# Residual rows of layer 0 loaded one column slice at a time, with the DVE waiting per slice

A Trainium2 kernel in raw Bass, reviewed for correctness before it was run.

## The reference

~~~python
import math
import jax, jax.numpy as jnp
from jax import lax
import numpy as np
D_MODEL = 2048
BATCH = 1
SEQ = 256
DEPTH = 2
GRID_W = 64
CTX_LEN = 256
N_MIXERS = 2
EPS = 1e-6
GLA_HEADS = 4
GLA_KEY_DIM = D_MODEL // 2
GLA_VAL_DIM = D_MODEL
GLA_DK = GLA_KEY_DIM // GLA_HEADS
GLA_DV = GLA_VAL_DIM // GLA_HEADS
GLA_GATE_RANK = 16
GLA_GATE_NORM = 16.0
GLA_CHUNK = 64
GLA_IN_DIM = 2 * GLA_KEY_DIM + 2 * GLA_VAL_DIM
DIFF_HEAD_DIM = 128
DIFF_HEADS = D_MODEL // (2 * DIFF_HEAD_DIM)
DIFF_VAL_DIM = 2 * DIFF_HEAD_DIM
DIFF_WIDTH = DIFF_HEADS * DIFF_VAL_DIM
DIFF_IN_DIM = 4 * DIFF_WIDTH
Q_BLOCK = 128
ROPE_BASE = 10000.0
kernel_name = "hybrid_gla_diffattn_prefix_dit"
def rmsnorm(x, w):
    xf = x.astype(jnp.float32)
    y = xf * lax.rsqrt(jnp.mean(xf * xf, axis=-1, keepdims=True) + EPS)
    return (y * w.astype(jnp.float32)).astype(x.dtype)
def adaln(cond, w, b):
    m = jax.nn.silu(cond) @ w + b
    return jnp.split(m, 3, axis=-1)
def axial_rope_tables(n_tokens):
    rows_n = n_tokens // GRID_W
    row = jnp.repeat(jnp.arange(rows_n), GRID_W).astype(jnp.float32)
    col = jnp.tile(jnp.arange(GRID_W), rows_n).astype(jnp.float32)
    half = DIFF_HEAD_DIM // 2
    inv_freq = ROPE_BASE ** (-jnp.arange(0, half, 2, dtype=jnp.float32) / half)
    ang_r = row[:, None] * inv_freq
    ang_c = col[:, None] * inv_freq
    ang = jnp.concatenate([ang_r, ang_r, ang_c, ang_c], axis=-1)
    return jnp.cos(ang), jnp.sin(ang)
def apply_axial_rope(t, cos, sin):
    q4 = DIFF_HEAD_DIM // 4
    x1, x2, x3, x4 = t[..., :q4], t[..., q4:2 * q4], t[..., 2 * q4:3 * q4], t[..., 3 * q4:]
    rot = jnp.concatenate([-x2, x1, -x4, x3], axis=-1)
    cb = cos[None, :, None, None, :]
    sb = sin[None, :, None, None, :]
    return (t * cb + rot * sb).astype(t.dtype)
def gla_scan(q, k, v, log_a, s0):
    b_, t_, h_, _ = q.shape
    dv = v.shape[-1]
    n = t_ // GLA_CHUNK
    def chunks(t):
        return t.astype(jnp.float32).reshape(b_, n, GLA_CHUNK, h_, t.shape[-1]).transpose(1, 0, 3, 2, 4)
    lower = jnp.tril(jnp.ones((GLA_CHUNK, GLA_CHUNK), dtype=bool))
    def step(S, inp):
        qc, kc, vc, ac = inp
        bcum = jnp.cumsum(ac, axis=-2)
        o_inter = jnp.einsum('bhid,bhde->bhie', qc * jnp.exp(bcum), S)
        rel = bcum[:, :, :, None, :] - bcum[:, :, None, :, :]
        decay = jnp.exp(jnp.where(lower[:, :, None], rel, -jnp.inf))
        scores = jnp.einsum('bhid,bhjd,bhijd->bhij', qc, kc, decay)
        o_intra = jnp.einsum('bhij,bhje->bhie', scores, vc)
        b_last = bcum[:, :, -1:, :]
        S_new = jnp.exp(b_last[:, :, 0, :])[..., None] * S + jnp.einsum(
            'bhjd,bhje->bhde', kc * jnp.exp(b_last - bcum), vc)
        return S_new, o_inter + o_intra
    s_fin, o = lax.scan(step, s0, (chunks(q), chunks(k), chunks(v), chunks(log_a)))
    o = o.transpose(1, 0, 3, 2, 4).reshape(b_, t_, h_, dv)
    return o, s_fin
def gla_bidir(q, k, v, la_f, la_b, s0_f, s0_b):
    o_f, s_f = gla_scan(q, k, v, la_f, s0_f)
    fl = lambda t: jnp.flip(t, axis=1)
    o_b, s_b = gla_scan(fl(q), fl(k), fl(v), fl(la_b), s0_b)
    return o_f + fl(o_b), s_f, s_b
def gla_mixer(h, hc, w_in, gate_a1, gate_a2, gate_b, gn_w, w_out, need_ctx):
    def project(t):
        bt, tt = t.shape[:2]
        p = t @ w_in
        q, k, v, g = jnp.split(p, [GLA_KEY_DIM, 2 * GLA_KEY_DIM, 2 * GLA_KEY_DIM + GLA_VAL_DIM], axis=-1)
        q = q.reshape(bt, tt, GLA_HEADS, GLA_DK) * (GLA_DK ** -0.5)
        k = k.reshape(bt, tt, GLA_HEADS, GLA_DK)
        v = v.reshape(bt, tt, GLA_HEADS, GLA_DV)
        tf = t.astype(jnp.float32)
        las = [(jax.nn.log_sigmoid((tf @ gate_a1[d]) @ gate_a2[d] + gate_b[d]) / GLA_GATE_NORM
                ).reshape(bt, tt, GLA_HEADS, GLA_DK) for d in range(2)]
        return q, k, v, g, las[0], las[1]
    def finish(o, g):
        bt, tt = o.shape[:2]
        o = rmsnorm(o, gn_w).reshape(bt, tt, GLA_VAL_DIM).astype(g.dtype)
        return (o * jax.nn.silu(g)) @ w_out
    b_ = h.shape[0]
    zeros = jnp.zeros((b_, GLA_HEADS, GLA_DK, GLA_DV), jnp.float32)
    qc, kc, vc, gc, lafc, labc = project(hc)
    o_c, s_f, s_b = gla_bidir(qc, kc, vc, lafc, labc, zeros, zeros)
    q, k, v, g, laf, lab = project(h)
    o, _, _ = gla_bidir(q, k, v, laf, lab, s_f, s_b)
    y = finish(o, g)
    yc = finish(o_c, gc) if need_ctx else None
    return y, yc
def diff_attend(qb, k_all, v_all, lam):
    s = jnp.einsum('bqhmd,bkhmd->bhmqk', qb, k_all) * (DIFF_HEAD_DIM ** -0.5)
    p = jax.nn.softmax(s, axis=-1)
    a = p[:, :, 0] - lam * p[:, :, 1]
    return jnp.einsum('bhqk,bkhe->bqhe', a, v_all)
def diff_mixer(h, hc, w_in, qn_w, kn_w, lam_v, subln_w, w_out, lambda_init, cos, sin, need_ctx):
    def project(t):
        bt, tt = t.shape[:2]
        q, k, v, g = jnp.split(t @ w_in, 4, axis=-1)
        q = rmsnorm(q.reshape(bt, tt, DIFF_HEADS, 2, DIFF_HEAD_DIM), qn_w)
        k = rmsnorm(k.reshape(bt, tt, DIFF_HEADS, 2, DIFF_HEAD_DIM), kn_w)
        v = v.reshape(bt, tt, DIFF_HEADS, DIFF_VAL_DIM)
        return q, k, v, g
    lv = lam_v.astype(jnp.float32)
    lam = jnp.exp(jnp.sum(lv[0] * lv[1])) - jnp.exp(jnp.sum(lv[2] * lv[3])) + lambda_init
    q, k, v, g = project(h)
    q = apply_axial_rope(q, cos, sin)
    k = apply_axial_rope(k, cos, sin)
    qc, kc, vc, gc = project(hc)
    f32 = jnp.float32
    k_all = jnp.concatenate([k, kc], axis=1).astype(f32)
    v_all = jnp.concatenate([v, vc], axis=1).astype(f32)
    b_, s_ = h.shape[:2]
    nblk = s_ // Q_BLOCK
    q_blocks = q.astype(f32).reshape(b_, nblk, Q_BLOCK, DIFF_HEADS, 2, DIFF_HEAD_DIM).transpose(1, 0, 2, 3, 4, 5)
    o = lax.map(lambda qb: diff_attend(qb, k_all, v_all, lam), q_blocks)
    o = o.transpose(1, 0, 2, 3, 4).reshape(b_, s_, DIFF_HEADS, DIFF_VAL_DIM)
    def finish(o, g):
        bt, tt = o.shape[:2]
        o = (rmsnorm(o, subln_w) * (1.0 - lambda_init)).reshape(bt, tt, DIFF_WIDTH).astype(g.dtype)
        return (o * jax.nn.silu(g)) @ w_out
    y = finish(o, g)
    yc = None
    if need_ctx:
        o_c = diff_attend(qc.astype(f32), kc.astype(f32), vc.astype(f32), lam)
        yc = finish(o_c, gc)
    return y, yc
def setup_inputs(seed: int = 0) -> dict:
    key = jax.random.key(seed)
    ks = jax.random.split(key, 24)
    n_a = (DEPTH + N_MIXERS - 1) // N_MIXERS
    n_b = DEPTH // N_MIXERS
    nrm = jax.random.normal
    f32 = jnp.float32
    D = D_MODEL
    return {
        "x": nrm(ks[0], (BATCH, SEQ, D), f32),
        "c": nrm(ks[1], (BATCH, D), f32),
        "ctx": nrm(ks[2], (BATCH, CTX_LEN, D), f32),
        "c_ctx": nrm(ks[3], (D,), f32),
        "norm_w": 1.0 + 0.02 * nrm(ks[4], (DEPTH, D), f32),
        "ada_w": nrm(ks[5], (DEPTH, D, 3 * D), f32) * D ** -0.5,
        "ada_b": 0.02 * nrm(ks[6], (DEPTH, 3 * D), f32),
        "gla_w_in": nrm(ks[7], (n_a, D, GLA_IN_DIM), f32) * D ** -0.5,
        "gla_gate_a1": nrm(ks[8], (n_a, 2, D, GLA_GATE_RANK), f32) * D ** -0.5,
        "gla_gate_a2": nrm(ks[9], (n_a, 2, GLA_GATE_RANK, GLA_KEY_DIM), f32) * GLA_GATE_RANK ** -0.5,
        "gla_gate_b": 0.1 * nrm(ks[10], (n_a, 2, GLA_KEY_DIM), f32),
        "gla_gn_w": 1.0 + 0.02 * nrm(ks[11], (n_a, GLA_DV), f32),
        "gla_w_out": nrm(ks[12], (n_a, GLA_VAL_DIM, D), f32) * GLA_VAL_DIM ** -0.5,
        "diff_w_in": nrm(ks[13], (n_b, D, DIFF_IN_DIM), f32) * D ** -0.5,
        "diff_qn_w": 1.0 + 0.02 * nrm(ks[14], (n_b, 2, DIFF_HEAD_DIM), f32),
        "diff_kn_w": 1.0 + 0.02 * nrm(ks[15], (n_b, 2, DIFF_HEAD_DIM), f32),
        "diff_lam": 0.1 * nrm(ks[16], (n_b, 4, DIFF_HEAD_DIM), f32),
        "diff_subln_w": 1.0 + 0.02 * nrm(ks[17], (n_b, DIFF_VAL_DIM), f32),
        "diff_w_out": nrm(ks[18], (n_b, DIFF_WIDTH, D), f32) * DIFF_WIDTH ** -0.5,
    }
def reference(x, c, ctx, c_ctx, norm_w, ada_w, ada_b,
              gla_w_in, gla_gate_a1, gla_gate_a2, gla_gate_b, gla_gn_w, gla_w_out,
              diff_w_in, diff_qn_w, diff_kn_w, diff_lam, diff_subln_w, diff_w_out):
    cos, sin = axial_rope_tables(x.shape[1])
    for i in range(DEPTH):
        last = i == DEPTH - 1
        j = i // N_MIXERS
        shift, scale, gate = adaln(c, ada_w[i], ada_b[i])
        shift_c, scale_c, gate_c = adaln(c_ctx, ada_w[i], ada_b[i])
        h = rmsnorm(x, norm_w[i]) * (1.0 + scale[:, None]) + shift[:, None]
        hc = rmsnorm(ctx, norm_w[i]) * (1.0 + scale_c) + shift_c
        if i % N_MIXERS == 0:
            y, yc = gla_mixer(h, hc, gla_w_in[j], gla_gate_a1[j], gla_gate_a2[j], gla_gate_b[j],
                              gla_gn_w[j], gla_w_out[j], not last)
        else:
            lambda_init = 0.8 - 0.6 * math.exp(-0.3 * i)
            y, yc = diff_mixer(h, hc, diff_w_in[j], diff_qn_w[j], diff_kn_w[j], diff_lam[j],
                               diff_subln_w[j], diff_w_out[j], lambda_init, cos, sin, not last)
        x = x + gate[:, None] * y
        if not last:
            ctx = ctx + gate_c * yc
    return x
_drawn_inputs = setup_inputs
def setup_inputs(seed=0):
    import zlib
    import numpy as np
    out = dict(_drawn_inputs(seed))
    spreads = {}
    factors = {'norm_w': 3.164,
     'gla_gn_w': 5.721,
     'diff_qn_w': 8.0,
     'diff_kn_w': 8.0,
     'diff_subln_w': 8.0}
    for name, (base, spread) in spreads.items():
        noise = np.random.default_rng([zlib.crc32(name.encode()), seed]).standard_normal(out[name].shape)
        drawn = base * np.exp(spread * noise) if base else spread * noise
        out[name] = __import__('jax').numpy.asarray(drawn.astype(out[name].dtype))
    for name, factor in factors.items():
        out[name] = (out[name] * factor).astype(out[name].dtype)
    return out
~~~

## The kernel before

This version passed the check below.

Parts that the change does not touch are left out, as marked.

~~~python
import math
from contextlib import ExitStack
import numpy as np
import concourse.bass as bass
from concourse import mybir
F32 = mybir.dt.float32
F32R = mybir.dt.float32r
I32 = mybir.dt.int32
ACT = mybir.ActivationFunctionType
ALU = mybir.AluOpType
AX = mybir.AxisListType
P = 128
D = 2048
NT = 4
TOK = NT * P
X0, X1, C0, C1 = range(NT)
NK = D // P
CW = 512
PAIRS = NK // 2
RING = 4
EPS = 1e-6
GRID_W = 64
ROPE_BASE = 10000.0
G_HEADS, G_DK, G_DV, G_RANK = 4, 256, 512, 16
G_NORM = 16.0
HALF = 64
A_HEADS, A_D, A_DV = 8, 128, 256
LAMBDA_INIT = 0.8 - 0.6 * math.exp(-0.3)
OUT0 = 3 * G_HEADS
DIFF = OUT0 + 4
OUT1 = DIFF + 2 * A_HEADS
CHUNKS = OUT1 + 4
QUADS = 32
HALF_COLS = D // 2
HALVES = 8
WEIGHS = HALVES * NK
# ... lines 37 to 68 left out
WEIGH_AT = weigh_table()
SUM_AT = [WEIGH_AT[NK * i + NK - 1] - 2 for i in range(HALVES)]
SUM_OUT = [n + 4 for n in SUM_AT]
COLUMNS_AT = {SUM_AT[3] + 4: 1, SUM_AT[5] + 2: 2}
BY_ACT = (2 * SHIFT1, 2 * SCALE1)
def sum_row(j, cond):
    return 32 * (2 * cond + j % 2) + j // 2
GROUPS = ((0, 4, 0, 8), (4, 4, 8, 16), (8, 4, 16, 24), (12, 2, 24, 28), (14, 2, 28, 32))
STARTS = len(GROUPS)
# ... lines 78 to 89 left out
ACT_TILES = (9, 11, 13, 15)
# ... lines 91 to 108 left out
V_C, V_CCTX, V_NORM, V_GATEB, V_GN, V_LAM, V_SUB, V_ROWS = 0, 16, 32, 64, 80, 84, 88, 90
# ... lines 110 to 117 left out
def build(nc, io, out):
    with ExitStack() as ctx:
        def sb(name, shape, dt=F32):
            return ctx.enter_context(nc.sbuf_tensor(name, shape, dt))
        def sem(name):
            return ctx.enter_context(nc.semaphore(name))
# ... lines 124 to 220 left out
        bank = [ctx.enter_context(nc.psum_tensor(f"bank{i}", [P, CW], F32)) for i in range(8)]
# ... lines 222 to 226 left out
        ada_in = [sem(f"ada_in{i}") for i in range(8)]
        xres_in = sem("xres_in")
        x1t_t, x1T_ok, x1s_ok = sem("x1t_t"), sem("x1T_ok"), sem("x1s_ok")
        rs1_diag, rs1_row_t = sem("rs1_diag"), sem("rs1_row_t")
# ... lines 231 to 278 left out
        gate_dram = nc.dram_tensor("gate_dram", (2, 2, D), F32, kind="Internal").ap()
# ... lines 280 to 303 left out
        CONSTS = 3 * 16 + 5
        @block.sync
        def _(sp):
# ... lines 307 to 309 left out
            def startup_quad(n):
# ... lines 311 to 319 left out
                first, count, begin, _ = GROUPS[group_of(n)]
                i, cols = n - begin, slice(first * P, (first + count) * P)
                quad = quad_slot[slot] if count == 4 else quad_slot[slot].rearrange("p j (a n) -> p (j a) n", a=2)
                for k in range(8 // count):
                    sp.dma_start(quad[:, 2 * k:2 * k + 2], aw0[:, 8 // count * i + k, 0:2, cols])\
                        .then_inc(ada_in[slot], 16)
            def modulation_tile(m):
# ... lines 327 to 342 left out
            for t in range(NT):
                src = io["x"][0] if t < C0 else io["ctx"][0]
                sp.dma_start(u[:, t, :], src[(t % 2) * P:(t % 2 + 1) * P, :]).then_inc(x_in[t], 16)
                if t == 1:
                    for dst, src in (
                        (vec1[V_C:V_C + NK], io["c"].rearrange("o (k p) -> (o k) p", p=P)),
                        (vec1[V_CCTX:V_CCTX + NK], io["c_ctx"].rearrange("(k p) -> k p", p=P)),
                        (vec1[V_NORM:V_NORM + 2 * NK], io["norm_w"].rearrange("l (k p) -> (l k) p", p=P)),
                    ):
                        sp.dma_start(dst, src).then_inc(vec_in, 16)
            def load_pair(c, p, parts):
                moves = parts(p)
                sp.wait_ge(w_split, c * PAIRS + (p + 1))
                for dst, src in moves:
                    sp.dma_start(dst, src).then_inc(raw_in[p % RING], 16)
            def side_by_side(w, first, second):
                n = CW // 2
# ... lines 360 to 451 left out
        def _(act):
# ... lines 453 to 470 left out
            def row_squares():
                for t in range(NT):
                    act.wait_ge(x_in[t], 16)
                    act.activation(hi[:, 4 * t:4 * t + 4, :].rearrange("p k n -> p (k n)"), u[:, t, :], ACT.Square,
                                   accum_out=stat[:, 0, t:t + 1])\
                        .then_inc(sq_ok, 1)
            for dst, src in (
                (vec1[V_GATEB:V_GATEB + 16], io["gla_gate_b"].rearrange("o d (k p) -> (o d k) p", p=P)),
                (vec1[V_GN:V_GN + 4], io["gla_gn_w"].rearrange("o (k p) -> (o k) p", p=P)),
# ... lines 480 to 482 left out
            ):
                act.dma_start(dst, src).then_inc(vec_in, 16)
            for dst, src in ((sel[:], io["sel"]), (mask1[:], io["mask1"]), (mask2[:], io["mask2"])):
                act.dma_start(dst, src).then_inc(const_in, 16)
            act.dma_start(work[0:2 * NK, NT * D:NT * D + P * G_RANK],
                          io["gla_gate_a1"][0].rearrange("d (k p) r -> (d k) (p r)", p=P)).then_inc(a1_in, 16)
# ... lines 489 to 520 left out
            for g, (first, count, _, _) in enumerate(GROUPS):
                if count == 4:
                    split(0, first // 2)
                group_rows(g)
                first_highs(g)
                split(0, (first + count) // 2 - 1)
            def decays(h, n):
                b = bcum[:, n, :]
                act.wait_ge(d_ok, h * 4 + (n + 1))
                st.step(act.activation(k2, q2, ACT.Exp, scale=-1.0 / G_NORM))
                act.activation(qh, b, ACT.Exp, scale=1.0 / G_NORM)
                act.activation(kb, kb, ACT.Exp, scale=-1.0 / G_NORM)
                act.activation(q1, q1, ACT.Exp, scale=1.0 / G_NORM)
                act.activation(k1, k1, ACT.Exp, scale=-1.0 / G_NORM)
                last = 0 if n < 2 else P - 1
                act.activation(g_tot[:], b.rearrange("p (t s) -> p t s", s=P)[:, :, last], ACT.Exp,
                               scale=1.0 / G_NORM)
                st.wait()
                act.activation(q2, q2, ACT.Exp, scale=1.0 / G_NORM).then_inc(e_ok, 1)
            def head_columns_out(h):
                for i in range(4):
                    act.wait_ge(ut0_t, 4 * h + i + 1)
                    act.activation(uT0[:, h, i], bank[4 + i % 3][:], ACT.Copy,
                                   scale=cols1[:, V_GN + i:V_GN + i + 1]).then_inc(uT0_ok, 1)
            def high_out0(p):
                for k in (2 * p, 2 * p + 1):
                    act.wait_ge(uT0_ok, k + 1)
                    act.wait_ge(pair_done, (OUT0 - 1) * PAIRS + (p + 1 + RING))
                    act.activation(hi[:, k, :], uT0[:, k // 4, k % 4], ACT.Copy).then_inc(hi_ok, 1)
            def high_last(i):
                act.wait_ge(ut0_t, 12 + i + 1)
                act.activation(hi[:, 12 + i, :], bank[4 + i % 3][:], ACT.Copy,
                               scale=cols1[:, V_GN + i:V_GN + i + 1]).then_inc(hi_ok, 1)
            def gla_head(h, first):
                c = h * 3
                if not first:
                    splits(c, range(4, 8))
                splits(c + 1, range(0, 1))
                if not first:
                    head_columns_out(h - 1)
                splits(c + 1, range(1, 4))
                for n in range(4):
                    act.wait_ge(logit_out, h * 4 + (n + 1))
                    st.step(act.activation(ln_t[:, n], bcum[:, n], ACT.Abs))
                    st.wait()
                    st.step(act.activation(ln_t[:, n], ln_t[:, n], ACT.Exp, scale=-1.0))
                    st.wait()
                    act.activation(ln_t[:, n], ln_t[:, n], ACT.Ln, bias=1.0).then_inc(ln_ok, 1)
                splits(c + 1, range(4, 6))
                decays(h, 0)
                splits(c + 1, range(6, 8))
                splits(c + 2, range(0, 2))
                decays(h, 1)
                splits(c + 2, range(2, 3))
                for t in range(NT):
                    if t == NT - 1:
                        act.wait_ge(pair_done, c * PAIRS + (2 * PAIRS + RING))
                    else:
                        act.wait_ge(acc_ok, h * 9 + (3 + t + 1))
                    act.activation(v_sb[:, t], bank[t][:], ACT.Copy).then_inc(freed[t], 1)
                splits(c + 2, range(3, 5))
                decays(h, 2)
                for t in range(NT):
                    act.wait_ge(freed[t], c + 2)
                act.activation(v_hi, v_sb, ACT.Copy).then_inc(v_hi_ok, 1)
                for p in range(5, 8):
                    split(c + 2, p)
                    if h == G_HEADS - 1:
                        high_out0(p - 5)
                decays(h, 3)
                for p in range(0, 4):
                    if p == 3:
                        for b in range(3):
                            act.wait_ge(at_ok, 3 * h + b + 1)
                            act.activation(at_hi[:, b], at[:, b], ACT.Copy).then_inc(at_hi_ok, 1)
                    split(c + 3, p)
                    if h == G_HEADS - 1 and p < 3:
                        high_out0(p + 3)
                for t in range(NT):
                    if t == NT - 1:
                        act.wait_ge(pair_done, c * PAIRS + (3 * PAIRS + RING))
                    else:
                        act.wait_ge(acc_ok, c * 3 + (6 + t + 1))
                    act.activation(silu_g[:, t], bank[t][:], ACT.Silu).then_inc(freed[t], 1)
                log_and_exp()
                for t in range(NT):
                    act.wait_ge(o_ok, h * 4 + (t + 1))
                    if t > 0:
                        act.wait_ge(sq_ok, h * NT + (NT + t))
                    act.activation(o_sq, bank[4 + t][:], ACT.Square, accum_out=stat[:, 0, t:t + 1])\
                        .then_inc(sq_ok, 1)
                rsqrt(h + 2, NT)
            gla_head(0, True)
            for h in range(1, G_HEADS):
                gla_head(h, False)
            def load_residual():
                act.wait_ge(acts_ok, NK + 12)
                for t in range(NT):
                    src = io["x"][0] if t < C0 else io["ctx"][0]
                    act.dma_start(u[:, t, :], src[(t % 2) * P:(t % 2 + 1) * P, :]).then_inc(xres_in, 16)
            def gates_out(layer, conds):
                for cond in range(conds):
                    for j in range(4):
                        row = sum_row(j, cond)
                        act.dma_start(gate_dram[layer, cond:cond + 1, j * CW:(j + 1) * CW], gate_sums[row:row + 1, :])\
                            .then_inc(gate_out, 16)
            def gate_rows(j):
                act.wait_ge(gate_out, 8 * 16)
                for cond in range(2):
                    act.dma_start(gate_row[:, cond], gate_dram[0, cond, j * CW:(j + 1) * CW].partition_broadcast(P))\
                        .then_inc(gate_in, 16)
            def gate1_rows():
                act.wait_ge(gate_out, 12 * 16)
                act.dma_start(gate1, gate_dram[1, 0].partition_broadcast(P)).then_inc(gate1_in, 16)
            act.wait_ge(half_out, 2)
            gates_out(0, 2)
            split(OUT0, 4)
            act.wait_ge(sq_ok, NT + NT * G_HEADS)
            act.wait_ge(at_split, 3 * G_HEADS)
            gate_rows(0)
            load_residual()
            split(OUT0, 5)
            high_last(0)
            high_last(1)
            split(OUT0, 6)
            high_last(2)
            high_last(3)
            split(OUT0, 7)
            def x1_columns_out(ks):
                for k in ks:
                    act.wait_ge(x1t_t, k + 1)
                    act.activation(x1T[:, k], x1_bank(k)[:], ACT.Copy).then_inc(x1T_ok, 1)
            def high1(k):
                act.wait_ge(x1s_ok, k + 1)
                for m in range(2):
                    x = slice(m * 2 * P, (m + 1) * 2 * P)
                    last = act.activation(hi[:, k, x], x1T[:, k, x], ACT.Identity, bias=mod[:, 2, k, m:m + 1])
                last.then_inc(hi_ok, 1)
            def slice_squares(j):
                for t in range(NT):
                    act.wait_ge(x1_ok, j * NT + t + 1)
                    if (j, t) != (0, 0):
                        act.wait_ge(sq_ok, NT + NT * G_HEADS + j * NT + t)
                    act.activation(x1_junk, u[:, t, j * CW:(j + 1) * CW], ACT.Square,
                                   accum_out=x1_sq[:, t, j:j + 1]).then_inc(sq_ok, 1)
            for j in range(1, 4):
                splits(j + OUT0, range(4))
                slice_squares(j - 1)
                gate_rows(j)
                splits(j + OUT0, range(4, 8))
                x1_columns_out(range(4 * j - 4, 4 * j))
            splits(DIFF, range(2))
            splits(DIFF, range(2, 4))
            slice_squares(3)
            rsqrt(G_HEADS + 2, NT)
            for k in range(NK):
                high1(k)
                if 1 <= k <= 3:
                    x1_columns_out((11 + k,))
                elif k == 4:
                    x1_columns_out((15,))
                if k >= 4 and k % 2 == 0 and k < 12:
                    split(DIFF, k // 2 + 2)
            def softmax(h, parts=range(4)):
                for i in parts:
                    act.wait_ge(max_ok, h * 4 + (i + 1))
                    act.activation(probs[:, i // 2, i % 2], bank[4 + i][:], ACT.Exp, bias=smx[:, 0, i:i + 1],
                                   scale=A_D ** -0.5, accum_out=smx[:, 1, i:i + 1]).then_inc(p_ok, 1)
            BATCH = G_HEADS + 2
            def keys_high(h):
                for m in range(2):
                    act.wait_ge(kt_t, h * 2 + (m + 1))
                    act.activation(kT_hi[:, m], bank[4 + m][:], ACT.Copy).then_inc(kT_hi_ok, 1)
            def queries_high(h):
                act.wait_ge(qt_t, h + 1)
                act.activation(qT_hi[:].rearrange("p m n -> p (m n)"), bank[6][:], ACT.Copy).then_inc(qT_hi_ok, 1)
            def high_out1(p):
                for k in (2 * p, 2 * p + 1):
                    if p < 7:
                        act.wait_ge(u1T_ok, p + 1)
                        act.wait_ge(pair_done, (OUT1 - 1) * PAIRS + (p + 1 + RING))
                    else:
                        act.wait_ge(u1T_ok, A_HEADS)
                    act.activation(hi[:, k, 0:2 * P], uT1[:, k], ACT.Copy).then_inc(hi_ok, 1)
            def attention_head(h, before):
                c = h * 2 + DIFF
                if before:
                    split(c, 4)
                    keys_high(h - 1)
                    split(c, 5)
                    queries_high(h - 1)
                    split(c, 6)
                    softmax(h - 1)
                    splits(c, range(7, 8))
                splits(c + 1, range(0, 3))
                if before:
                    rsqrt(h * 3 + BATCH, 2)
                splits(c + 1, range(3, 4))
                rsqrt(h * 3 + (BATCH + 1), 8)
                splits(c + 1, range(4, 8))
                if h == A_HEADS - 1:
                    for p in range(4):
                        split(c + 2, p)
                        high_out1(p)
                else:
                    splits(c + 2, range(0, 4))
                for t in range(2):
                    act.wait_ge(freed[2 * (h % 2) + t], qg_freed(h) + 1)
                if h == 0:
                    act.wait_ge(rope_ok, 1)
                act.activation(silu_ag, qg[:, :, A_DV:CW], ACT.Silu).then_inc(g_ok, 1)
                log_and_exp()
                rsqrt(h * 3 + (BATCH + 2), 4)
            act.wait_ge(acts_ok, 3 * NK)
            for i, name in enumerate(("cos", "sin", "cos", "sin")):
                act.dma_start(rope[:, i], io[name].rearrange("(t p) n -> p t n", p=P)).then_inc(rows_in, 16)
            act.dma_start(knw, io["diff_kn_w"][0].rearrange("m n -> (m n)").partition_broadcast(P))\
                .then_inc(rows_in, 16)
            act.dma_start(silu_ag[:, 0], io["diff_qn_w"][0].rearrange("m n -> (m n)").partition_broadcast(P))\
                .then_inc(rows_in, 16)
            attention_head(0, False)
            for h in range(1, A_HEADS):
                attention_head(h, True)
                if h == A_HEADS - 2:
                    act.wait_ge(half_out, HALVES)
                    gates_out(1, 1)
                    act.wait_ge(half_sum, HALVES)
                    gate1_rows()
            for p in range(4, 7):
                split(OUT1, p)
                high_out1(p)
                if p == 4:
                    keys_high(A_HEADS - 1)
            queries_high(A_HEADS - 1)
            splits(OUT1, range(7, 8))
            splits(OUT1 + 1, range(0, 1))
            softmax(A_HEADS - 1, range(0, 2))
            splits(OUT1 + 1, range(1, 2))
            softmax(A_HEADS - 1, range(2, 4))
            splits(OUT1 + 1, range(2, 7))
            rsqrt(A_HEADS * 3 + BATCH, 2)
            high_out1(7)
            splits(OUT1 + 1, range(7, 8))
# ... lines 764 to 778 left out
        def _(pe):
# ... lines 780 to 833 left out
            ALL = tuple((t, t) for t in range(NT))
            def project_pair(c, p, tiles, rows_stationary, frees=None, acts=None, halves=range(2)):
                pe.wait_ge(w_split, c * PAIRS + (p + 1 + RING))
                for j in halves:
# ... lines 838 to 840 left out
                    for t, b in tiles:
                        if k == 0 and frees is not None:
                            pe.wait_ge(freed[b], frees(b))
                        x = slice(t * P, (t + 1) * P)
                        if rows_stationary:
                            ops = ((hi[:, k, x], wl), (hi[:, k, x], wh), (lo[:, k, x], wh))
# ... lines 847 to 949 left out
            def gate_logits(h):
                pe.wait_ge(a2_in, h * 64 + 64)
                pe.wait_ge(uT0_ok, 4 * h)
                for n in (0, 2, 1, 3):
                    rows = slice(2 * G_RANK, 4 * G_RANK) if n < 2 else slice(0, 2 * G_RANK)
                    if n == 3:
                        pe.wait_ge(logit_out, h * 4 + 1)
# ... lines 957 to 962 left out
            DIAG = {X0: (6, 0), X1: (6, 384), C0: (4, 256), C1: (5, 384)}
            def tok(v, t, n=P, at_=0):
                return v[:, t * P + at_:t * P + at_ + n]
            def unit_scores(h, n):
# ... lines 967 to 978 left out
                for t in range(NT):
                    b, at_ = DIAG[t]
                    low, high = slice(0, HALF), slice(HALF, P)
                    if back:
                        score(bank[b][high, at_:at_ + HALF], k1[:, t], q1[:, t])
# ... lines 984 to 994 left out
            READ = {X0: ((C0, 0, 0), (C1, 1, 0), (X0, 2, 0), (X1, 2, 256)),
# ... lines 996 to 1128 left out
            def output_pair(s):
# ... lines 1130 to 1132 left out
                for e in range(2):
# ... lines 1134 to 1136 left out
                    for t in range(2):
                        b = 2 * (j % 2) + t
                        if k == 0:
                            pe.wait_ge(freed[b], BANKS1 + j // 2)
                        x = slice(t * P, (t + 1) * P)
                        for i, (a, w) in enumerate(((hi[:, k, x], wl), (hi[:, k, x], wh), (lo[:, k, x], wh))):
                            last = pe.matmul(bank[b][:], a, w, start=(k == 0 and i == 0), stop=(k == NK - 1 and i == 2))
# ... lines 1144 to 1153 left out
        def _(dve):
# ... lines 1155 to 1187 left out
            def add_half(i):
# ... lines 1189 to 1192 left out
                else:
                    dve.wait_ge(gate_b_in, 8 * 16 * (1 if i < 2 else 2))
                    rows = slice(0, P if i < 2 else P // 2)
                    dve.tensor_tensor(gate_sums[rows], gate_sums[rows], bank[7][rows], ALU.add).then_inc(half_out, 1)
            def lows(c, ps):
# ... lines 1198 to 1230 left out
            def take_group(g):
                first, count, _, _ = GROUPS[g]
                dve.wait_ge(mod_sum, g + 1)
                tiles = slice(first, first + count)
                dve.tensor_tensor(mod[:, 0:2, tiles],
                                  bank[6 + g % 2][:, 0:4 * count].rearrange("p (n s m) -> p s n m", s=2, m=2),
# ... lines 1237 to 1250 left out
            def modulated(layer):
                def emit(k, dst, src):
                    for m in range(2):
                        x = slice(m * 2 * P, (m + 1) * 2 * P)
                        last = dve.tensor_scalar(dst[:, x], src[:, x], mod[:, 2 * layer + 1, k, m:m + 1],
                                                 mod[:, 2 * layer, k, m:m + 1], ALU.mult, ALU.add)
                    return last
# ... lines 1258 to 1311 left out
            def unit_tildes(h, n, between):
# ... lines 1313 to 1315 left out
                mid, split_at, tot = (HALF // 2, HALF, 0) if back else (HALF // 2 - 1, HALF - 1, P - 1)
                near, far = (slice(0, HALF), slice(HALF, P)) if back else (slice(HALF, P), slice(0, HALF))
                if n > 0:
                    dve.wait_ge(unit_done, h * 4 + n)
# ... lines 1320 to 1340 left out
            DIAG = {X0: (2, 0), X1: (2, 384), C0: (0, 256), C1: (1, 384)}
# ... lines 1342 to 1353 left out
            def gla_head(h, first):
# ... lines 1355 to 1363 left out
                        dve.tensor_copy(qkT[:, t], bank[t][:]).then_inc(freed[t], 1)
                if first:
                    dve.wait_ge(z_ok, 1)
                    dve.tensor_copy(zT[:], bank[4][0:4 * G_RANK, :]).then_inc(zT_ok, 1)
                else:
                    dve.wait_ge(u_ok, h * NT)
                for n in range(4):
                    dve.wait_ge(logit_ok, h * 4 + (1, 3, 3, 4)[n])
                    dr = 1 if n < 2 else 0
                    bias = cols1[:, bass.ds(h * 2 + (V_GATEB + 8 * dr + n % 2), 1)]
                    dve.tensor_scalar(bcum[:, n], bank[4 + n % 3][:], bias, None, ALU.add).then_inc(logit_out, 1)
                for n in range(4):
                    dve.wait_ge(ln_ok, h * 4 + (n + 1))
                    st.step(dve.scalar_tensor_tensor(ln_t[:, n], bcum[:, n], 0.0, ln_t[:, n], ALU.min, ALU.subtract))
                    st.wait()
                    for t in range(NT):
                        src, dst = ln_t[:, n, t * P:(t + 1) * P], bcum[:, n, t * P:(t + 1) * P]
                        if n < 2:
                            src, dst = src[:, ::-1], dst[:, ::-1]
                        last = dve.tensor_tensor_scan(dst, ones[:], src, 0.0, ALU.mult, ALU.add)
                    if n == 1:
                        low(c + 1, 3)
                st.step(last)
                st.wait()
                unit_tildes(h, 0, (c + 1, range(4, 6)))
                lows(c + 1, range(6, 8))
                lows(c + 2, range(0, 2))
                unit_tildes(h, 1, (c + 2, ()))
                lows(c + 2, range(2, 4))
                unit_tildes(h, 2, (c + 2, range(4, 5)))
                d2 = bank[7][:, 256:512].rearrange("p (t s) -> p t s", s=HALF)
                for half in range(2):
                    r = slice(half * HALF, (half + 1) * HALF)
                    last = dve.copy_predicated(d2m[r, :, r], mask2[r].unsqueeze(1).broadcast_to([HALF, NT, HALF]), d2[r])
                last.then_inc(d2_ok, 1)
                if h < G_HEADS - 1:
                    lows(c + 2, range(5, 7))
                    unit_tildes(h, 3, (c + 2, range(7, 8)))
                    value_lows(h)
                    lows(c + 3, range(0, 3))
                else:
                    low(c + 2, 5)
                    low_out0(0)
                    low(c + 2, 6)
                    unit_tildes(h, 3, (c + 2, range(7, 8)))
                    value_lows(h)
                    low_out0(1)
                    low_out0(2)
                    for p in range(3):
                        low(c + 3, p)
                        low_out0(p + 3)
                dve.wait_ge(unit_done, h * 4 + 4)
                dve.tensor_copy(at[:, 0, 0:256], bank[4][:, 0:256])
                for t in range(NT):
                    b, col = DIAG[t]
                    last = dve.copy_predicated(d1m[:, t, :], mask1[:], bank[4 + b][:, col:col + P])
                st.step(last)
                dve.tensor_copy(at[:, 0, 384:512], bank[4][:, 384:512])
                dve.tensor_copy(at[:, 1, 0:384], bank[5][:, 0:384])
                dve.tensor_copy(at[:, 2, 128:384], bank[6][:, 128:384])
                st.wait()
                for t in (C0, C1, X0, X1):
                    b, col = DIAG[t]
                    last = dve.tensor_tensor(at[:, b, col:col + P], d1m[:, t, :], d2m[:, t, :], ALU.add)
                    if t != X0:
                        last.then_inc(at_ok, 1)
                for b in range(3):
                    dve.wait_ge(at_hi_ok, 3 * h + b + 1)
                    dve.tensor_tensor(at_lo[:, b], at[:, b], at_hi[:, b].bitcast(F32), ALU.subtract).then_inc(at_split, 1)
                low(c + 3, 3)
                dve.wait_ge(sq_ok, h * NT + 2 * NT)
                inverse_rms(h + 2, NT, G_DV)
                for t in range(NT):
                    dve.scalar_tensor_tensor(o_sb[:, t], bank[4 + t][:], stat[:, 2, t:t + 1],
                                             silu_g[:, t], ALU.mult, ALU.mult).then_inc(u_ok, 1)
            gla_head(0, True)
            for h in range(1, G_HEADS):
                gla_head(h, False)
            lows(OUT0, range(4, 6))
            low_last(0)
            low_last(1)
            low(OUT0, 6)
            low_last(2)
            low_last(3)
            low(OUT0, 7)
            def after_layer0(j):
                c = j + OUT0
                if j > 0:
                    lows(c, range(4, 8))
                lows(c + 1, range(0, 3))
                if j == 0:
                    take_columns(1, 3)
                if j == 3:
                    take_columns(2, 4)
                dve.wait_ge(gate_in, 32 * j + 32)
                dve.wait_ge(xres_in, 64)
                for t in range(NT):
                    complete(j * 3 + 3 * OUT0, c, t)
                    dve.tensor_tensor(y_part[:, t], bank[t][:], gate_row[:, t // 2], ALU.mult).then_inc(freed[t], 1)
                for t in range(NT):
                    x1 = u[:, t, bass.ds(j * CW, CW)]
                    dve.wait_ge(freed[t], c + 1)
                    dve.tensor_tensor(x1, y_part[:, t], x1, ALU.add).then_inc(x1_ok, 1)
                if j < 3:
                    low(c + 1, 3)
            for j in range(4):
                after_layer0(j)
            scale_columns(1, STARTS + 2)
            dve.wait_ge(sq_ok, NT + NT * G_HEADS + 4 * NT)
            st.step(dve.tensor_reduce(stat[:, 0, 0:NT], x1_sq[:], AX.X, ALU.add))
            st.wait()
            inverse_rms(G_HEADS + 2, NT, D)
            dve.tensor_tensor(diag1, ident[:].unsqueeze(1).broadcast_to([P, NT, P]),
                              stat[:, 2, 0:NT].unsqueeze(2).broadcast_to([P, NT, P]), ALU.mult).then_inc(rs1_diag, 1)
            def scaled1(k):
                dve.wait_ge(x1T_ok, k + 1)
                for m in range(2):
                    x = slice(m * 2 * P, (m + 1) * 2 * P)
                    last = dve.scalar_tensor_tensor(x1T[:, k, x], x1T[:, k, x], mod[:, 3, k, m:m + 1], bank[6][:, x],
                                                    ALU.mult, ALU.mult)
                last.then_inc(x1s_ok, 1)
            def remainder1(k):
                dve.wait_ge(hi_ok, 2 * NK + k + 1)
                for m in range(2):
                    x = slice(m * 2 * P, (m + 1) * 2 * P)
                    last = dve.scalar_tensor_tensor(lo[:, k, x], x1T[:, k, x], mod[:, 2, k, m:m + 1],
                                                    hi[:, k, x].bitcast(F32), ALU.add, ALU.subtract)
                last.then_inc(acts_ok, 1)
            low(DIFF, 3)
            dve.wait_ge(rs1_row_t, 1)
            for k in range(NK):
                scaled1(k)
                if k > 0:
                    remainder1(k - 1)
                if k in (5, 7, 9, 11):
                    low(DIFF, (k + 3) // 2)
            remainder1(NK - 1)
            def swapped(dst, src, tab):
                def g(v):
                    return v.rearrange("p t (g a s) -> p t g a s", a=2, s=32)
                for a in range(2):
                    last = dve.tensor_tensor(g(dst)[:, :, :, a], g(src)[:, :, :, 1 - a], g(tab)[:, :, :, a], ALU.mult)
                return last
            def rope_tables():
                dve.wait_ge(rows_in, 16 * 6)
                for i, w in ((0, silu_ag[:, 0]), (2, knw)):
                    for t in range(2):
                        dve.tensor_tensor(rope[:, i, t], rope[:, i, t], w, ALU.mult)
                        last = swapped(rope[:, i + 1, t:t + 1], w.unsqueeze(1), rope[:, i + 1, t:t + 1])
                last.then_inc(rope_ok, 1)
                dve.wait_ge(rope_ok, 1)
            def flat(v):
                return v.rearrange("p a b -> p (a b)")
            def rotate(n, tmp, i, normed_into, between):
                a, b = tmp
                dve.tensor_tensor(a, n, rope[:, i], ALU.mult)
                st.step(swapped(b, n, rope[:, i + 1]))
                lows(*between)
                st.wait()
                return dve.tensor_tensor(normed_into, a, b, ALU.add)
            def squares(dst, src, groups):
                st.step(dve.tensor_tensor(dst, src, src, ALU.mult))
                st.wait()
                st.step(dve.tensor_reduce(stat[:, 0, 0:groups],
                                          flat(dst).rearrange("p (g d) -> p g d", g=groups), AX.X, ALU.add))
                st.wait()
            BATCH = G_HEADS + 2
            def keys(h):
                c = h * 2 + DIFF
                for i, t in enumerate(kv_order(h)):
                    complete(h * 4 + 3 * DIFF, c, i)
                    dve.tensor_copy(kv[:, t], bank[t][:]).then_inc(freed[t], 1)
                low(c + 1, 3)
                if h == 0:
                    rope_tables()
                dve.wait_ge(freed[t], kv_freed(h, t) + 1)
                k_raw = kv[:, :, 0:256]
                squares(k_t, k_raw, 8)
                inverse_rms(h * 3 + (BATCH + 1), 8, A_D)
                low(c + 1, 4)
                rs = stat[:, 2, 0:8].rearrange("p (t m) -> p t m", m=2)
                for m in range(2):
                    last = dve.tensor_tensor(k_n[:, :, m * P:(m + 1) * P], k_raw[:, :, m * P:(m + 1) * P],
                                             rs[:, :, m:m + 1].broadcast_to([P, NT, P]), ALU.mult)
                st.step(last)
                low(c + 1, 5)
                st.wait()
                dve.tensor_tensor(k_n[:, 2:4], k_n[:, 2:4], knw.unsqueeze(1).broadcast_to([P, 2, 256]), ALU.mult)
                rotate(k_n[:, 0:2], (k_t[:, 0:2], k_t[:, 2:4]), 2, k_n[:, 0:2], (c + 1, range(6, 8)))\
                    .then_inc(k_ok, 1)
            def outputs_out(h):
# ... lines 1555 to 1702 left out
INPUTS = ("x", "c", "ctx", "c_ctx", "norm_w", "ada_w", "ada_b", "gla_w_in", "gla_gate_a1", "gla_gate_a2",
          "gla_gate_b", "gla_gn_w", "gla_w_out", "diff_w_in", "diff_qn_w", "diff_kn_w", "diff_lam",
          "diff_subln_w", "diff_w_out")
def constants():
    n = 2 * P
    row = np.repeat(np.arange(n // GRID_W), GRID_W).astype(np.float32)
    col = np.tile(np.arange(GRID_W), n // GRID_W).astype(np.float32)
# ... lines 1710 to 1712 left out
    sign = np.tile(np.repeat(np.float32([-1, 1]), A_D // 4), 2)
# ... lines 1714 to 1717 left out
    return {
        "cos": np.tile(np.cos(ang), (1, 2)).astype(np.float32),
        "sin": np.tile(np.sin(ang) * sign, (1, 2)).astype(np.float32),
# ... lines 1721 to 1727 left out
def kernel(**inputs):
# ... lines 1729 to 1732 left out
    for name, a in list((n, inputs[n]) for n in INPUTS) + list(constants().items()):
        a = np.ascontiguousarray(a)
        arrays[f"in_{name}"] = a
        io[name] = nc.dram_tensor(f"in_{name}", a.shape, mybir.dt.from_np(a.dtype), kind="ExternalInput").ap()
    out = nc.dram_tensor("result", (1, 2 * P, D), F32, kind="ExternalOutput").ap()
# ... lines 1738 to 1740 left out
~~~

## The change

The residual `x`/`ctx` rows were fetched into `u` by four full-width DMAs during the first chunk of the layer-0 output projection. This version fetches one 512-column slice per output chunk: slice 0 where the old load stood, and slices 1 to 3 inside the ACT loop over `j`. Each burst is a quarter of the size and competes less with the weight stream. The DVE then waits for `64 * (j + 1)` on `xres_in`, so it needs only the slices fetched so far.

~~~diff
--- before.py
+++ after.py
@@ -612,13 +612,14 @@
                 rsqrt(h + 2, NT)
             gla_head(0, True)
             for h in range(1, G_HEADS):
                 gla_head(h, False)
-            def load_residual():
+            def load_residual(j):
                 act.wait_ge(acts_ok, NK + 12)
+                cols = slice(j * CW, (j + 1) * CW)
                 for t in range(NT):
                     src = io["x"][0] if t < C0 else io["ctx"][0]
-                    act.dma_start(u[:, t, :], src[(t % 2) * P:(t % 2 + 1) * P, :]).then_inc(xres_in, 16)
+                    act.dma_start(u[:, t, cols], src[(t % 2) * P:(t % 2 + 1) * P, cols]).then_inc(xres_in, 16)
             def gates_out(layer, conds):
                 for cond in range(conds):
                     for j in range(4):
                         row = sum_row(j, cond)
@@ -637,9 +638,9 @@
             split(OUT0, 4)
             act.wait_ge(sq_ok, NT + NT * G_HEADS)
             act.wait_ge(at_split, 3 * G_HEADS)
             gate_rows(0)
-            load_residual()
+            load_residual(0)
             split(OUT0, 5)
             high_last(0)
             high_last(1)
             split(OUT0, 6)
@@ -664,8 +665,9 @@
                     act.activation(x1_junk, u[:, t, j * CW:(j + 1) * CW], ACT.Square,
                                    accum_out=x1_sq[:, t, j:j + 1]).then_inc(sq_ok, 1)
             for j in range(1, 4):
                 splits(j + OUT0, range(4))
+                load_residual(j)
                 slice_squares(j - 1)
                 gate_rows(j)
                 splits(j + OUT0, range(4, 8))
                 x1_columns_out(range(4 * j - 4, 4 * j))
@@ -1455,9 +1457,9 @@
                     take_columns(1, 3)
                 if j == 3:
                     take_columns(2, 4)
                 dve.wait_ge(gate_in, 32 * j + 32)
-                dve.wait_ge(xres_in, 64)
+                dve.wait_ge(xres_in, 64 * (j + 1))
                 for t in range(NT):
                     complete(j * 3 + 3 * OUT0, c, t)
                     dve.tensor_tensor(y_part[:, t], bank[t][:], gate_row[:, t // 2], ALU.mult).then_inc(freed[t], 1)
                 for t in range(NT):
~~~

## The check

The check is the build for the chip, then a run in the instruction-level simulator with its race detector on. The run must end, and the outputs must be finite and agree with the reference within bounds. The ways it can end:

A. it passes
B. a data race: two accesses to the same memory (SBUF, PSUM or DRAM) that nothing orders, a PSUM bank conflict among them
C. a semaphore race: a wait that different increments can meet, or an increment or clear that is not ordered with a wait and can change what the wait sees
D. deadlock or hang: instructions wait on each other for ever, whether the build finds the cycle, the simulator stops, or the run times out
E. NaN or inf turns up in an output or on the way
F. wrong values: finite, but they differ from the reference by more than the check allows
G. a read of memory that was never written or still holds another tile's data, or an access out of bounds
H. the build refuses the kernel: no space, an operand or instruction that the hardware rules do not allow, or a check of the builder such as low-precision accumulation
I. the chip stops the program with an error

## The review, before the run

**Counts.** Each `load_residual(j)` issues NT = 4 DMAs of 16, so the totals are 64, 128, 192 and 256. `dve.wait_ge(xres_in, 64 * (j + 1))` asks for the same four values. No wait is out of reach.

**Deadlock.** ACT issues slice j after `splits(j + OUT0, range(4))`. Those splits need raw pairs and `pair_done` of chunk `OUT0 + j - 1`, which do not depend on slice j. The `acts_ok` wait at `NK + 12` is already met on later calls. No cycle.

**Shapes and bounds.** `u[:, t, cols]` and `src[..., cols]` are both [128, 512], with `cols` ending at 2048. All four slices are written before `after_layer0(j)` reads them.

**Reuse of `u`.** The first load still follows the `sq_ok`, `at_split` and `acts_ok` waits, and later loads follow it on the same engine. Slice j's columns are disjoint from those of slice j-1, which the DVE completes and `slice_squares(j - 1)` reads. `x1_junk` cannot lie in `u`, since the old version had all of `u` loaded by then. No data overlap found.

**`gate_in`, for comparison.** `gate_rows(j)` stands after `slice_squares(j - 1)`. That waits for `x1_ok` up to `j * NT`, which the DVE raises only after its `gate_in` wait of trip j-1. A new group of `gate_in` increments therefore cannot start until the previous wait has passed.

**`xres_in`, the least trusted place.** `load_residual(j)` stands before `slice_squares(j - 1)`, so that protection is missing. For j = 1, ACT has passed only these since slice 0 was issued:
- `split(OUT0, 5..7)` and `high_last`;
- `splits(OUT0 + 1, range(4))`.

With the RING offset of 4 seen in the visible waits, the last of these splits needs pair `OUT0*8 + 7` finished on PE and lowered on the DVE. The DVE does `low(OUT0, 7)` before it enters `after_layer0(0)`. Nothing there requires the DVE to have passed `wait_ge(xres_in, 64)`. `low(c + 1, 3)`, the first weight remainder after that wait, is not needed by split 3 of the same chunk. ACT itself never waits on `xres_in`.

So the four DMAs of slice 1 can be in flight while slice 0 is still in flight, and before the DVE's wait. The value 64 can then be 48 from slice 0 plus 16 from slice 1, with one token tile of slice 0 not landed. The same holds for j = 2: the splits of `OUT0 + 2` need only `lows(OUT0 + 1, 4..8)`, which the DVE runs before its wait for 128. j = 3 repeats it for 192.

Issue order on one queue does not close this. The Trainium skill's page "DMA: Bandwidth & Descriptors" says completion is not FIFO per issuing engine and asks for one semaphore per in-flight slot. The kernel elsewhere keeps `x_in[t]`, `ada_in[slot]` and `raw_in[slot]` separate. The old `xres_in` had a single group and a single total, so it was sound.

In simulated time slice 0 has probably landed long before, so values should be right. What remains is increments that are not ordered with a wait on the same semaphore and can change what the wait sees, which a race detector is built to reject. A pass would need the detector to treat the ACT queue's completions as ordered, or to judge only by the order observed.

**Numerics.** Same data and same arithmetic; nothing changes if the loads land in time.

A 0.24, B 0.07, C 0.62, D 0.02, E 0.01, F 0.01, G 0.01, H 0.01, I 0.01

Forecast: C

## The result

The version failed with a semaphore race.

~~~text
SemaphoreRace: Activation (I-2128) increments semaphore 120:xres_in from 64 to 80 and is not ordered after DVE (I-12249)'s wait for it >= 64, which can be met by Activation (I-2094) (incremented it to 16), Activation (I-2095) (incremented it to 32), Activation (I-2096) (incremented it to 48), Activation (I-2097) (incremented it to 64) and also by Activation (I-2095) (incremented it to 32), Activation (I-2096) (incremented it to 48), Activation (I-2097) (incremented it to 64) and this update: on hardware the wait may pass after either.
~~~

## The repair

A later version passed the same check. Against the failing version:

~~~diff
--- before.py
+++ after.py
@@ -660,20 +660,20 @@
             def slice_squares(j):
                 for t in range(NT):
                     act.wait_ge(x1_ok, j * NT + t + 1)
                     if (j, t) != (0, 0):
                         act.wait_ge(sq_ok, NT + NT * G_HEADS + j * NT + t)
                     act.activation(x1_junk, u[:, t, j * CW:(j + 1) * CW], ACT.Square,
                                    accum_out=x1_sq[:, t, j:j + 1]).then_inc(sq_ok, 1)
             for j in range(1, 4):
                 splits(j + OUT0, range(4))
+                slice_squares(j - 1)
                 load_residual(j)
-                slice_squares(j - 1)
                 gate_rows(j)
                 splits(j + OUT0, range(4, 8))
                 x1_columns_out(range(4 * j - 4, 4 * j))
             splits(DIFF, range(2))
             splits(DIFF, range(2, 4))
             slice_squares(3)
             rsqrt(G_HEADS + 2, NT)
             for k in range(NK):
                 high1(k)
~~~

## Why

**The fault.** One semaphore, `xres_in`, now counts four groups of DMAs, and a later group can be issued before the DVE has passed its wait for the earlier one. The ACT lines are these:

- `load_residual(0)`, after `gate_rows(0)`.
- In the loop, `splits(j + OUT0, range(4))`, then `load_residual(j)`, then `slice_squares(j - 1)`.

The DVE side is `dve.wait_ge(xres_in, 64 * (j + 1))`.

**Reading the message.** Only `load_residual` increments `xres_in` in the code shown, by 16 for each of NT = 4 DMAs. The first call takes it to 16, 32, 48 and 64. These are the four increments the tool lists as I-2094 to I-2097. The fifth increment, 64 to 80, is I-2128. By that count it comes from the first DMA of `load_residual(1)`. Only trip j = 0 of `after_layer0` waits for 64, so DVE I-12249 is that wait.

The tool then names two sets that reach 64. One is I-2094 to I-2097. The other is I-2095, I-2096, I-2097 and I-2128. The second leaves out I-2094, so the wait could pass while one token tile of slice 0 has not landed.

**Why nothing orders them.** Between the two loads ACT does splits and `high_last` work. The visible waits use an offset of RING = 4 pairs. On that pattern, split 3 of chunk `OUT0 + 1` needs pair 7 of chunk `OUT0`. The DVE issues `low(OUT0, 7)` before it enters `after_layer0(0)`. So ACT can reach `load_residual(1)` without the DVE having passed its wait for 64. The body of `split` is left out, but the message confirms that no order exists.

Trips 2 and 3 of the ACT loop have the same shape, against the DVE's waits for 128 and 192. The DVE runs `lows(c, range(4, 8))` before its `xres_in` wait. The printed message covers only the wait for 64, so those trips are read from the code alone.

**The repair.** Putting `slice_squares(j - 1)` ahead of `load_residual(j)` removes the race. `slice_squares(j - 1)` contains `act.wait_ge(x1_ok, j * NT + t + 1)`, where its own `j` is one less than the loop's. The DVE increments `x1_ok` for that trip in `dve.tensor_tensor(x1, y_part[:, t], x1, ALU.add)`, which stands after that trip's `xres_in` wait.

So ACT cannot issue slice j until the DVE has passed its wait for `64 * j`. Only the DMAs of slices 0 to j - 1 can then meet that wait. This is a true cure: the mixed set is impossible on any timing. It is the same chain that already protected `gate_rows(j)` and `gate_in`.

**What the repair leaves as it was.** The column slicing in `load_residual` and the changed DVE threshold are kept by the passing version. The increments and waits always balanced, at 64, 128, 192 and 256. `gate_rows`, `x1_columns_out` and the splits keep their order among themselves.

**Not settled.** No timing is shown. The repair issues slices 1 to 3 behind further waits, and whether it keeps any benefit over the single full-width load cannot be told.

## On a chip

Harm is possible on a chip: the skill page "DMA: Bandwidth & Descriptors" says completion is not FIFO per issuing engine, and reports stale data read on trn2 when two DMAs in flight shared one semaphore. Here the DVE could add `y_part` to a tile of `u` that has not landed, and by the code the late DMA could then overwrite the in-place `x1`. How often slice 0 would still be in flight when slice 1 is issued is not shown.

## The review in hindsight

The review was right, in both the letter and the mechanism. The deciding step was to compare `xres_in` with `gate_in`. It saw that `gate_rows(j)` stands after `slice_squares(j - 1)`, and that `load_residual(j)` stands before it, "so that protection is missing".

It then checked that the intervening splits gave no order. `low(OUT0, 7)` is issued before `after_layer0(0)` starts, so the DVE need not have passed the wait for 64. Its predicted mixture, 48 from slice 0 plus 16 from slice 1, is the second set in the message.

It left two ways to pass: a detector that treats the queue's completions as ordered, or one that judges by observed order only. The message closes both. The alternative set omits the first DMA issued, and the increment was rejected although it was observed going from 64 to 80, after slice 0 had completed.

## What to carry to other kernels

When one DMA group counted on a semaphore is split into several groups on the same semaphore, matching totals are not enough. For each later group, find the wait that keeps its issue behind the consumer's wait for the earlier group. Issue order on one queue does not supply it, because completions are not FIFO. If there is no such wait, move the issue behind one that the consumer signals after its own wait, let the issuing engine first wait for the earlier group's full count, or give each group in flight its own semaphore. Either way, check separately that the destination is free when each group is issued.
